# A change to a kernel

A Trainium2 kernel in raw Bass for eight cores. Each change is traced through the code before it is run; then its result is given, and at the end why.

## The inputs

From the reference program:

~~~python
D_MODEL = 1024
BATCH = 1
SEQ = 1024
DEPTH = 1
DEC_BATCH = 8
DEC_SEQ = 8
PAST_LEN = 8192
PAGE_SIZE = 128
D_MIX = D_MODEL
D_RG = D_MIX // 2
D_SG = D_MIX - D_RG
RG_HEADS = 8
RG_HEAD_DIM = D_RG // RG_HEADS
SG_HEADS = 8
SG_HEAD_DIM = D_SG // SG_HEADS
CHUNK = 128
CONV_W = 4
LRU_C = 8.0
D_FF = 4 * D_MODEL
D_IN = 2 * D_RG + 2 * D_SG
EPS = 1e-6
kernel_name = 'hymba_rglru_gmlp_decoder_step'
_drawn_inputs = setup_inputs
def setup_inputs(seed: int = 0) -> dict:
    key = jax.random.key(seed)
    ks = jax.random.split(key, 32)
    f32 = jnp.float32
    def nrm(k, shape, scale):
        return jax.random.normal(k, shape, f32) * scale
    p_lru = jax.random.uniform(ks[12], (DEPTH, D_RG), f32, 0.9, 0.999)
    return {
        'x_prompt': nrm(ks[0], (BATCH, SEQ, D_MODEL), 1.0),
        'x_sample': nrm(ks[1], (DEC_BATCH, DEC_SEQ, D_MODEL), 1.0),
        'c_prompt': nrm(ks[2], (BATCH, D_MODEL), 1.0),
        'c_sample': nrm(ks[3], (DEC_BATCH, D_MODEL), 1.0),
        'state_conv': nrm(ks[4], (DEPTH, DEC_BATCH, CONV_W - 1, D_RG), 1.0),
        'state_rglru': nrm(ks[5], (DEPTH, DEC_BATCH, D_RG), 0.5),
        'w_ada': nrm(ks[6], (DEPTH, D_MODEL, 6 * D_MODEL), 0.5 * D_MODEL ** -0.5),
        'b_ada': nrm(ks[7], (DEPTH, 6 * D_MODEL), 0.1),
        'g_mix': 1.0 + nrm(ks[8], (DEPTH, D_MODEL), 0.1),
        'g_ffn': 1.0 + nrm(ks[9], (DEPTH, D_MODEL), 0.1),
        'w_in': nrm(ks[10], (DEPTH, D_MODEL, D_IN), D_MODEL ** -0.5),
        'conv_w': nrm(ks[11], (DEPTH, CONV_W, D_RG), CONV_W ** -0.5),
        'conv_b': nrm(ks[13], (DEPTH, D_RG), 0.02),
        'w_ra': nrm(ks[14], (DEPTH, RG_HEADS, RG_HEAD_DIM, RG_HEAD_DIM), RG_HEAD_DIM ** -0.5),
        'b_ra': nrm(ks[15], (DEPTH, RG_HEADS, RG_HEAD_DIM), 0.02),
        'w_ri': nrm(ks[16], (DEPTH, RG_HEADS, RG_HEAD_DIM, RG_HEAD_DIM), RG_HEAD_DIM ** -0.5),
        'b_ri': nrm(ks[17], (DEPTH, RG_HEADS, RG_HEAD_DIM), 0.02),
        'lru_l': jnp.log(p_lru) - jnp.log1p(-p_lru),
        'ln_v_g': 1.0 + nrm(ks[18], (DEPTH, D_SG), 0.1),
        'ln_v_b': nrm(ks[19], (DEPTH, D_SG), 0.02),
        'w_s': nrm(ks[20], (DEPTH, SG_HEADS, CHUNK, CHUNK), 0.5 * CHUNK ** -0.5),
        'b_s': 1.0 + nrm(ks[21], (DEPTH, SG_HEADS, CHUNK), 0.1),
        'g_rg': 1.0 + nrm(ks[22], (DEPTH, D_RG), 0.1),
        'g_sg': 1.0 + nrm(ks[23], (DEPTH, D_SG), 0.1),
        'w_out': nrm(ks[24], (DEPTH, D_MIX, D_MODEL), D_MIX ** -0.5),
        'w_ff1': nrm(ks[25], (DEPTH, D_MODEL, D_FF), D_MODEL ** -0.5),
        'w_ff2': nrm(ks[26], (DEPTH, D_FF, D_MODEL), D_FF ** -0.5),
        'g_final': 1.0 + nrm(ks[27], (D_MODEL,), 0.1),
    }
def setup_inputs(seed=0):
    import zlib
    import numpy as np
    out = dict(_drawn_inputs(seed))
    spreads = {}
    factors = {'b_ra': 8.0, 'b_ri': 8.0, 'ln_v_g': 7.918, 'ln_v_b': 8.0}
    for name, (base, spread) in spreads.items():
        noise = np.random.default_rng([zlib.crc32(name.encode()), seed]).standard_normal(out[name].shape)
        drawn = base * np.exp(spread * noise) if base else spread * noise
        out[name] = __import__('jax').numpy.asarray(drawn.astype(out[name].dtype))
    for name, factor in factors.items():
        out[name] = (out[name] * factor).astype(out[name].dtype)
    return out
~~~

## The kernel

This version passes the check below. Parts that the changes do not touch are left out, as marked.

~~~python
from contextlib import ExitStack
import numpy as np
import concourse.bass as bass
import concourse.mybir as mybir
from concourse.bass_utils import run_bass_kernel_spmd
F32 = mybir.dt.float32
ALU = mybir.AluOpType
ACT = mybir.ActivationFunctionType
CORES = 8
P = 128
D = 1024
KD = D // P
SEQ = 1024
CHUNK = SEQ // CORES
TB = 8
OWN = CHUNK + TB
TOK = SEQ + TB
OWN0 = TOK - OWN
D_RG = D_SG = D // 2
JB = D_RG // P
D_FF = 4 * D
CONV_W = 4
HALO = CONV_W - 1
HEADS, HD = 8, 64
# ... lines 25 to 27 left out
SMP0 = SMP_HALO + HALO
ROW_W = SMP0 + TB + 2
# ... lines 30 to 33 left out
assert sum(n for _, n in SCAN_GROUPS) == SCAN_W and ROW_W >= SCAN_W + HALO
GROUPS = [(0, 344), (344, 344), (688, 346)]
SS_GROUPS = [(SEQ, TB), (0, 512), (512, 512)]
EXT = OWN + 2
LAST_PROMPT = SEQ - GROUPS[2][0]
N_ADA = 6 * KD
C_BADA, C_GMIX, C_GFFN, C_GFIN = 0, N_ADA, N_ADA + KD, N_ADA + 2 * KD
# ... lines 41 to 49 left out
ADA, TILES, STRIPS = 12, 4, 4
# ... lines 51 to 71 left out
ROW_STEPS, ROWS_X = 2, 3
V_NORMED = 8
def plan_banks():
# ... lines 75 to 78 left out
    def groups(name, banks):
        for g, bank in enumerate(banks):
            take((name, g), bank)
    def take_all(*takes):
        for name, bank in takes:
            take(name, bank)
# ... lines 85 to 93 stand in the diff
    groups("gr1", (4, 5, 6))
    groups("gi1", (7, 3, 4))
    take("adaR4", 5)
    groups("xr3", (0, 1, 2))
    take_all(("v0", 6), ("v1", 7), ("adaR5", 3))
    groups("gr2", (4, 5, 0))
    groups("gi2", (1, 2, 4))
    take_all(("u0", 6), ("u1", 7), ("vt", 5), ("vts", 0), ("adaR6", 3))
    groups("gr3", (1, 2, 4))
    groups("gi3", (5, 0, 1))
    take_all(("mixs", 2), ("mix", 3), ("adaR7", 4), ("adaR8", 0), ("ss_sg", 2), ("adaR9", 1))
    groups("out", (5, 6, 7))
    take_all(("ss_rg", 2), ("adaR10", 0), ("adaR11", 1), ("ss_x1", 2))
    groups("y", (0, 1, 2))
    take("ss_y", 7)
    return use
USE = plan_banks()
# ... lines 111 to 121 stand in the diff
    ln_d = dram("ln", [P, 2, D_SG])
    y_d = dram("y", [P, KD, OWN], "ExternalOutput")
    v_d = dram("v", [P, JB, OWN], "ExternalOutput")
    tails_d = dram("tails", [P, JB, 8], "ExternalOutput")
    with ExitStack() as ctx:
        sem = lambda name: ctx.enter_context(nc.semaphore(name))
        psum = [ctx.enter_context(nc.psum_tensor(f"bank{b}", [P, 512], F32)) for b in range(8)]
# ... lines 129 to 136 left out
        def new(name, shape, dt=F32):
            return at(name, shape, space(int(np.prod(shape))), dt)
# ... lines 139 to 141 left out
        w_xr = at("w_xr_sb", [2, KD, D_RG // 2], off_xr)
        off_hm = space(KD * (TOK + 2))
        hm = at("hm", [KD, TOK + 2], off_hm)
        over_w_xr, over_hm = at("over_w_xr", [PIECE], off_xr), at("over_hm", [2, PIECE], off_hm)
        slots = [ring[:, n, :] for n in range(RING)] + [over_w_xr[:, :], over_hm[:, 0, :], over_hm[:, 1, :]]
        rstd_x = new("rstd_x", [TOK])
        off_t = [space(ROWS_X * ROW_W)] + [space(2 * ROW_W) for _ in range(4)]
        row = at("row", [ROWS_X, ROW_W], off_t[0])
        xc, rr, ig, aa = (at(n, [2, ROW_W], o) for n, o in zip(("xc", "rr", "ig", "aa"), off_t[1:]))
        squares_x = [t[:, b, 0:TOK] for t in (rr, aa) for b in range(2)] + [ig[:, 1, 0:TOK]]
        ss_x = ig[:, 0, 0:TOK]
        sq_x = lambda k: squares_x[(k - 1) % 5] if k > 0 else ss_x
# ... lines 154 to 160 left out
        x1 = new("x1", [KD, OWN])
        RG = new("RG", [JB, OWN])
        vT = new("vT", [JB, OWN])
        SG = new("SG", [JB, OWN])
        off_v_tok = space(2 * D_SG)
        v_tok = at("v_tok", [2, D_SG], off_v_tok)
        sq_sg = at("sq_sg", [JB, OWN], off_v_tok)
        sq_rg = new("sq_rg", [JB, OWN])
# ... lines 169 to 174 stand in the diff
        gates = new("gates_sb", [2, JB, P])
        wsT = new("wsT", [HEADS, CHUNK])
        bs = new("bs_sb", [JB, OWN])
        ln = new("ln_sb", [2, D_SG])
        ones = new("ones", [P])
        ada_t = new("ada_t", [2, P])
        ident = new("ident", [P])
        eps = new("eps", [1])
        tails = new("tails_sb", [JB, 8])
        rs = new("rs", [5, OWN])
        shift = new("shift", [4 * JB, 2])
        bn, mv, v_std = new("bn", [2, 6]), new("mv", [2, 2]), new("v_std", [2])
        lam = new("lam", [7, JB])
        decay, decay_n = new("decay", [JB]), new("decay_n", [JB])
        full = [sem(f"bank{b}_full") for b in range(8)]
# ... lines 190 to 199 stand in the diff
            y_full x2_done y_ready""".split()
        S = {n: sem(n) for n in names}
        slot_of = lambda name: SLOT[AT[name]]
# ... lines 203 to 208 stand in the diff
            kind, i = name
            if kind == "ada":
                when_full(eng, f"adaR{i}")
            elif kind == "out":
                when_full(eng, ("out", 1 + i))
            elif kind == "ff":
                eng.wait_ge(S["ff2_done"], i + 1)
            else:
                when_full(eng, f"{kind}1")
        def claim(pe, name):
            bank, turn = USE[name]
            if turn > 0:
                pe.wait_ge(free[bank], turn)
            return psum[bank]
        def when_full(eng, name):
            bank, turn = USE[name]
            eng.wait_ge(full[bank], turn + 1)
            return psum[bank]
        def when_read(eng, name):
            bank, turn = USE[name]
            eng.wait_ge(free[bank], turn + 1)
        full_of = lambda name: full[USE[name][0]]
        free_of = lambda name: free[USE[name][0]]
# ... lines 232 to 237 left out
        T_XR, T_YG, T_V, T_U = (JB * i for i in range(4))
        block = ctx.enter_context(nc.Block())
        @block.sync
        def _(sp):
            def load(i):
                before = [n for n in range(i) if SLOT[n] == SLOT[i]]
                if before:
                    piece_read(sp, ORDER[before[-1]])
                elif SLOT[i] == RING:
                    when_full(sp, ("xr3", 2))
                elif SLOT[i] > RING:
                    when_full(sp, "u1")
                to = slots[SLOT[i]]
                if ORDER[i][0] != "ff":
                    sp.dma_start(to, pieces_d[i]).then_inc(slot_in[SLOT[i]], 16)
                else:
                    half = PIECE // 2
# ... lines 255 to 274 stand in the diff
            sp.dma_start(wsT[:], ws_d).then_inc(S["ws_in"], 16)
            sp.dma_start(ln[:], ln_d).then_inc(S["ln_in"], 16)
            sp.dma_start(bs[:], bs_d).then_inc(S["bs_in"], 16)
            for i in range(7, len(ORDER)):
                load(i)
            for h in range(2):
                sp.wait_ge(S["y_ready"], h + 1)
                sp.dma_start(y_d[:, 4 * h:4 * h + 4, :], y_out[:, 4 * h:4 * h + 4, :]).then_inc(S["y_stored"], 16)
            sp.wait_ge(S["y_stored"], 32)
            sp.wait_ge(S["v_stored"], 16)
            sp.wait_ge(S["tails_stored"], 16)
        @block.gpsimd
        def _(pool):
# ... lines 288 to 290 left out
            g.memset(ident[:], 0.0).then_inc(S["consts_set"], 1)
# ... lines 292 to 295 left out
            def halo(j):
                if j >= ROWS_X:
                    pool.wait_ge(S["term_done"], j - ROWS_X + 1)
                g.memset(row[:, j % ROWS_X, 0:HALO], 0.0).then_inc(S["halo_done"], 1)
                g.memset(row[:, j % ROWS_X, SMP0 + TB:ROW_W], 0.0).then_inc(S["halo_done"], 1)
                g.tensor_copy(row[:, j % ROWS_X, SMP_HALO:SMP0], par[:, C_STATE + HALO * j:C_STATE + HALO * j + HALO]
                              ).then_inc(S["halo_done"], 1)
            def keep_rows(j):
                pool.wait_ge(S["row_step"], ROW_STEPS * (j + 1))
                g.tensor_copy(tails[:, j, 0:HALO], row[:, j % ROWS_X, SMP_HALO - HALO:SMP_HALO])
                g.tensor_copy(tails[:, j, HALO:2 * HALO], row[:, j % ROWS_X, SMP0 + TB - HALO:SMP0 + TB]).then_inc(S["row_kept"], 1)
            def gate_input(j):
                b = j % 2
                when_read(pool, (f"gi{j}", 2))
                g.tensor_tensor(ig[:, b, 0:SCAN_W], ig[:, b, 0:SCAN_W], xc[:, b, 0:SCAN_W], ALU.mult
                                ).then_inc(S["ix_done"], 1)
            def keep_state(j):
                b = j % 2
                pool.wait_ge(S["scan_done"], j + 1)
                g.tensor_copy(tails[:, j, 6:7], rr[:, b, SEQ - 1:SEQ])
                g.tensor_copy(tails[:, j, 7:8], rr[:, b, SCAN_SMP + TB - 1:SCAN_SMP + TB]).then_inc(S["h_tail"], 1)
            g.tensor_copy(hm[:, :, SEQ:TOK], par[:, C_XS:C_XS + KD * TB].rearrange("p (k t) -> p k t", k=KD)
# ... lines 318 to 326 stand in the diff
            keep_rows(2)
            gate_input(0)
            gate_input(1)
# ... lines 330 to 342 left out
            for i in range(3):
                o0, o1 = 3 * i, min(3 * i + 3, KD)
                pool.wait_ge(S["x1_done"], o1)
                g.tensor_tensor(sq_own[:, o0:o1, :], x1[:, o0:o1, :], x1[:, o0:o1, :], ALU.mult).then_inc(S["x_out_sq"], 1)
        @block.tensor
# ... lines 348 to 356 stand in the diff
                    for e in range(STRIPS):
                        last = mm(bank[32 * e:32 * e + 32, 0:P], silu[:, k, :], w[:, k, e, :],
# ... lines 359 to 377 stand in the diff
                bank = claim(pe, ("ss_x", i))
                mm(bank[:, 0:n], ones[:], ss_x[:, c:c + n], start=True, stop=True).then_inc(full_of(("ss_x", i)), 1)
            def gate_products(j, q):
                if j == 0 and q == 0:
                    pe.wait_ge(S["gates_in"], 16)
                pe.wait_ge(S["tap_done"], HALO * (j + 1))
                name = ("gr", "gi")[q]
                for i, (c, n) in enumerate(SCAN_GROUPS):
                    bank = claim(pe, (f"{name}{j}", i))
                    mm(bank[:, 0:n], gates[:, q, j, :], xc[:, j % 2, c:c + n], start=True, stop=True
                       ).then_inc(full_of((f"{name}{j}", i)), 1)
# ... lines 389 to 394 stand in the diff
                    o = 2 * h + q
                    for k in range(KD):
                        last = mm(bank[:, EXT * q:EXT * q + EXT], w[:, k, P * o:P * o + P], hm[:, k, OWN0:TOK + 2],
                                  start=k == 0, stop=k == KD - 1)
                last.then_inc(full_of(f"{name}{h}"), 1)
            def v_by_token(use, c, n):
                pe.wait_ge(S["v_done"], 2 * JB)
                bank = claim(pe, use)
                for j in range(JB):
                    last = nc.tensor.transpose(bank[0:n, P * j:P * j + P], vT[:, j, c:c + n], ident[:])
                last.then_inc(full_of(use), 1)
            def mix_tokens(use, i, n):
# ... lines 407 to 409 left out
                for h in range(HEADS):
                    e, j = h % 2, h // 2
                    last = mm(bank[HD * e:HD * e + HD, n * j:n * j + n], v_tok[0:n, i, HD * h:HD * h + HD],
                              wsT[0:n, h, 0:n], start=True, stop=True)
                last.then_inc(full_of(use), 1)
            def sum_own(use, squares, tiles, ready):
                bank = claim(pe, use)
                for k in range(tiles):
                    if k in ready:
                        pe.wait_ge(*ready[k])
                    last = mm(bank[:, 0:OWN], ones[:], squares[:, k, :], start=k == 0, stop=k == tiles - 1)
# ... lines 421 to 440 stand in the diff
                gate_products(j, 0)
                gate_products(j, 1)
            ada_rows(4)
# ... lines 444 to 446 left out
            ada_rows(5)
# ... lines 448 to 462 left out
            def project_out(k0, ready, o0=0, o1=KD):
                pe.wait_ge(ready, JB)
                for o in range(o0, o1):
# ... lines 466 to 471 left out
                    for k in range(k0, k0 + JB):
                        last = mm(bank[:, OWN * (o % 3):OWN * (o % 3) + OWN], w[:, k, P * (o % 4):P * (o % 4) + P],
                                  merged[:, k, :], start=k == JB and o % 3 == 0, stop=k == JB - 1, skip_group_check=True)
                    if k0 == 0 and (o % 3 == 2 or o == KD - 1):
                        last.then_inc(full_of(("out", o // 3)), 1)
# ... lines 477 to 482 left out
            def ff_in(b):
# ... lines 484 to 494 left out
                for c, k in order:
# ... lines 496 to 498 left out
                    last = mm(psum[3 + b % 2][:, EXT * c:EXT * c + EXT], w[:, k, P * c:P * c + P], hf[:, k, :],
                              start=k == 0 and (b > 0 or c == 0), stop=k == KD - 1, skip_group_check=b == 0)
                last.then_inc(S["ff1_done"], 1)
            def ff_out(b):
# ... lines 503 to 507 left out
                for o in range(KD):
# ... lines 509 to 511 left out
                    for c in range(2):
                        last = mm(psum[i][:, OWN * q:OWN * q + OWN], w[:, c, P * o:P * o + P],
                                  hidden[:, b % 2, c, :], start=b == 0 and c == 0 and q == 0,
                                  stop=final and c == 1, skip_group_check=True)
                    if final:
                        last.then_inc(S["y_full"], 1)
                if not final:
                    last.then_inc(S["ff2_done"], 1)
# ... lines 520 to 527 left out
        def _(act):
            s = nc.scalar
            act.dma_start(par[:], par_d).then_inc(S["par_in"], 16)
            act.wait_ge(S["cond_in"], 16)
# ... lines 532 to 559 stand in the diff
            def gate_values(j):
                b = j % 2
                if j >= 2:
                    act.wait_ge(S["rg_done"], j - 1)
                    act.wait_ge(S["h_tail"], j - 1)
                for name, dst, bias in (("gr", rr, C_BRA), ("gi", ig, C_BRI)):
                    for i, (c, n) in enumerate(SCAN_GROUPS):
                        bank = when_full(act, (f"{name}{j}", i))
                        s.activation(dst[:, b, c:c + n], bank[:, 0:n], ACT.Sigmoid, bias=par_at(bias + j)
                                     ).then_inc(free_of((f"{name}{j}", i)), 1)
            def decays(j):
# ... lines 571 to 573 left out
                act.wait_ge(S["lam_step"], LAM_STEPS)
# ... lines 575 to 579 left out
                act.wait_ge(S["row_kept"], j + 1)
                act.wait_ge(S["tap_done"], HALO * (j + 1))
                s.activation(row[:, j % ROWS_X, 0:SCAN_W], aa[:, b, 0:SCAN_W], ACT.Square).then_inc(S["act_chain"], 1)
            def roots(j):
                act.wait_ge(S["a_kept"], 3 * j + 3)
                s.activation(row[:, j % ROWS_X, 0:SCAN_W], row[:, j % ROWS_X, 0:SCAN_W], ACT.Sqrt).then_inc(S["root_done"], 1)
# ... lines 586 to 593 left out
            def square_rg(j):
                act.wait_ge(S["rg_done"], j + 1)
                s.activation(sq_rg[:, j, :], RG[:, j, :], ACT.Square).then_inc(S["rg_sq"], 1)
# ... lines 597 to 609 left out
            for i, (r, use) in enumerate(((P, "vt"), (TB, "vts"))):
                bank = when_full(act, use)
                s.activation(v_tok[0:r, i, :], bank[0:r, 0:D_SG], ACT.Copy).then_inc(free_of(use), 1)
# ... lines 613 to 618 left out
            def root(use, n, d):
                bank = when_full(act, use)
                s.activation(rs[:, n, :], bank[:, 0:OWN], ACT.Sqrt, bias=eps[:], scale=1.0 / d).then_inc(free_of(use), 1)
            act.wait_ge(S["sg_done"], 2 * JB)
            s.activation(sq_sg[:], SG[:], ACT.Square).then_inc(S["sg_sq"], 1)
# ... lines 624 to 627 left out
            root("ss_rg", N_RG, D_RG)
            def squares(i):
                act.wait_ge(S["x2_done"], min(3 * i + 3, KD))
                s.activation(sq_own[:, 3 * i:min(3 * i + 3, KD), :], x1[:, 3 * i:min(3 * i + 3, KD), :], ACT.Square
# ... lines 632 to 638 stand in the diff
            for i in range(3):
                squares(i)
            root("ss_y", N_Y, D)
        @block.vector
        def _(dve):
            v = nc.vector
            v.memset(silu[:, :, 2:32], 0.0).then_inc(S["silu_ready"], 1)
            dve.wait_ge(S["silu_step"], 1)
            v.tensor_tensor(silu[:, :, 0:2], silu[:, :, 0:2], cond[:], ALU.mult).then_inc(S["silu_ready"], 1)
            dve.wait_ge(S["par_in"], 16)
            def add_square(k):
                dve.wait_ge(S["x_sq"], k + 1)
                if k > 1:
                    dve.wait_ge(S["x_sq_added"], k - 1)
                v.tensor_tensor(ss_x, ss_x, sq_x(k), ALU.add).then_inc(S["x_sq_added"], 1)
            def add_bias(i):
                bank = when_full(dve, f"adaR{i}")
                turned = ada_t[:, i % 2, :]
                v.transpose(turned, bank[:, 0:P]).then_inc(free_of(f"adaR{i}"), 1)
                when_read(dve, f"adaR{i}")
                v.tensor_tensor(ada[:, 4 * i:4 * i + TILES, :],
                                turned.rearrange("p (m r) -> p m r", m=TILES)[:, :, 0:2],
                                par[:, C_BADA + 4 * i:C_BADA + 4 * i + TILES].unsqueeze(2).to_broadcast([P, TILES, 2]),
                                ALU.add).then_inc(S["ada_ready"], 1)
                dve.wait_ge(S["ada_ready"], i + 1)
            def gain(dst, m, c, k0, k1):
                v.scalar_tensor_tensor(dst[:, k0:k1, :], ada[:, m:m + k1 - k0, :], 1.0,
                                       par[:, c + k0:c + k1].unsqueeze(2).to_broadcast([P, k1 - k0, 2]), ALU.add, ALU.mult
# ... lines 667 to 682 stand in the diff
            v.scalar_tensor_tensor(lam[:, 0, :], raw_l, -1.0, raw_l, ALU.mult, ALU.max).then_inc(S["lam_step"], 1)
            steps = [1]
            def step(ins):
                steps[0] += 1
                ins.then_inc(S["lam_step"], 1)
                dve.wait_ge(S["lam_step"], steps[0])
            u, num, s1, s2, ser, low = (lam[:, i, :] for i in (1, 2, 3, 4, 5, 6))
            dve.wait_ge(S["lam_exp"], 1)
# ... lines 691 to 693 left out
            step(v.tensor_tensor(s2, s1, s1, ALU.mult))
            step(v.tensor_scalar(ser, s2, 1.0 / 17.0, None, ALU.mult))
            for d in (15, 13, 11, 9, 7, 5, 3):
                step(v.scalar_tensor_tensor(ser, ser, 1.0 / d, s2, ALU.add, ALU.mult))
            step(v.scalar_tensor_tensor(ser, ser, 1.0, s1, ALU.add, ALU.mult))
            step(v.tensor_scalar(low, raw_l, 0.0, None, ALU.min))
            step(v.scalar_tensor_tensor(low, ser, -2.0, low, ALU.mult, ALU.add))
# ... lines 701 to 718 stand in the diff
                    bank = when_full(dve, (f"xr{j}", i))
                    c, n = GROUPS[i][0], GROUPS[i][1] if i < 2 else LAST_PROMPT
# ... lines 721 to 728 stand in the diff
                    v.tensor_scalar(row[:, j % ROWS_X, c:c + w], row[:, j % ROWS_X, c:c + w], shift[:, T_XR + j, n:n + 1], None, ALU.add
                                    ).then_inc(S["row_step"], 1)
            def scale_pair(name, h, dst, tile, scaled):
                dve.wait_ge(S["own_rstd"], 1)
                bank = pair(when_full(dve, f"{name}{h}"))
                v.tensor_copy(shift[:, tile + 2 * h:tile + 2 * h + 2, :], bank[:, :, OWN:EXT])
                v.tensor_tensor(dst[:, 2 * h:2 * h + 2, :], bank[:, :, 0:OWN],
                                rs[:, N_X, :].unsqueeze(1).to_broadcast([P, 2, OWN]), ALU.mult
                                ).then_inc(free_of(f"{name}{h}"), 1)
                when_read(dve, f"{name}{h}")
                dve.sem_inc(scaled, 1)
            def mask_row(j):
                dve.wait_ge(S["row_step"], ROW_STEPS * (j + 1))
                before = by_chunk(row[:, j % ROWS_X, :])[:, :, 0:HALO]
                v.tensor_tensor(before, before, par[:, C_KEEP:C_KEEP + CORES].unsqueeze(2).to_broadcast([P, CORES, HALO]),
                                ALU.mult).then_inc(S["row_masked"], 1)
            def taps(j):
                b = j % 2
                dve.wait_ge(S["row_masked"], j + 1)
                if j >= 2:
                    dve.wait_ge(S["ix_done"], j - 1)
                v.tensor_scalar(xc[:, b, 0:SCAN_W], row[:, j % ROWS_X, 0:SCAN_W], par_at(C_CW + CONV_W * j), par_at(C_CB + j),
                                ALU.mult, ALU.add).then_inc(S["first_tap_done"], 1)
                dve.wait_ge(S["first_tap_done"], j + 1)
                for k in range(1, CONV_W):
                    if k > 1:
                        dve.wait_ge(S["tap_done"], HALO * j + k - 1)
                    v.scalar_tensor_tensor(xc[:, b, 0:SCAN_W], row[:, j % ROWS_X, k:k + SCAN_W], par_at(C_CW + CONV_W * j + k),
                                           xc[:, b, 0:SCAN_W], ALU.mult, ALU.add).then_inc(S["tap_done"], 1)
            def scan_input(j):
                b = j % 2
                dve.wait_ge(S["act_chain"], 2 * j + 2)
                v.scalar_tensor_tensor(row[:, j % ROWS_X, 0:SCAN_W], row[:, j % ROWS_X, 0:SCAN_W], 1.0, rr[:, b, 0:SCAN_W],
                                       ALU.add, ALU.mult).then_inc(S["q_done"], 1)
                first_a = by_chunk(aa[:, b, :])[:, :, 0]
                v.tensor_tensor(first_a, first_a, par[:, C_KEEP:C_KEEP + CORES], ALU.mult).then_inc(S["a_kept"], 1)
                dve.wait_ge(S["q_done"], j + 1)
                first_q = by_chunk(row[:, j % ROWS_X, :])[:, :, 0]
                v.tensor_tensor(first_q, first_q, par[:, C_START:C_START + CORES], ALU.max).then_inc(S["a_kept"], 1)
# ... lines 768 to 780 left out
            def gate_branch(j):
                b = j % 2
                dve.wait_ge(S["scan_done"], j + 1)
                dve.wait_ge(S["gelu_done"], 2 * (j + 1))
                v.tensor_tensor(RG[:, j, 0:CHUNK], RG[:, j, 0:CHUNK], rr[:, b, SEQ - CHUNK:SEQ], ALU.mult)
                v.tensor_tensor(RG[:, j, CHUNK:OWN], RG[:, j, CHUNK:OWN], rr[:, b, SCAN_SMP:SCAN_SMP + TB], ALU.mult
# ... lines 787 to 798 stand in the diff
            scan_input(0)
            scan_input(1)
            for j in range(2):
                scan(j)
                gate_branch(j)
# ... lines 804 to 809 stand in the diff
            scan_input(2)
            for h in range(2):
                scale_pair("u", h, SG, T_U, S["u_scaled"])
            for i, (r, use) in enumerate(((P, "vt"), (TB, "vts"))):
                when_read(dve, use)
# ... lines 815 to 821 left out
            for i, r in enumerate((P, TB)):
                v.tensor_scalar(v_tok[0:r, i, :], v_tok[0:r, i, :], mv[0:r, i, 0:1], v_std[0:r, i:i + 1],
                                ALU.subtract, ALU.mult).then_inc(S["v_norm"], 1)
            dve.wait_ge(S["ln_in"], 16)
            for q, op in enumerate((ALU.mult, ALU.add)):
                for i, r in enumerate((P, TB)):
                    dve.wait_ge(S["v_norm"], 2 * q + i + 3)
                    v.tensor_tensor(v_tok[0:r, i, :], v_tok[0:r, i, :], ln[0:r, q, :], op).then_inc(S["v_norm"], 1)
# ... lines 830 to 833 left out
            for use, c, n in (("mixs", CHUNK, TB), ("mix", 0, CHUNK)):
                bank = when_full(dve, use)
                v.tensor_tensor(bs[:, :, c:c + n], bank[:, 0:JB * n].rearrange("p (j t) -> p j t", j=JB),
                                bs[:, :, c:c + n], ALU.add).then_inc(free_of(use), 1)
# ... lines 838 to 840 left out
            for j in range(JB):
                for c, t0, t1 in ((0, 0, CHUNK), (1, CHUNK, OWN)):
                    v.scalar_tensor_tensor(SG[:, j, t0:t1], SG[:, j, t0:t1], shift[:, T_U + j, c:c + 1], bs[:, j, t0:t1],
                                           ALU.add, ALU.mult).then_inc(S["sg_done"], 1)
# ... lines 845 to 852 left out
            def residual(src, o, gate, done):
                for c, t0, t1 in ((0, 0, CHUNK), (1, CHUNK, OWN)):
                    ins = v.scalar_tensor_tensor(x1[:, o, t0:t1], src[:, t0:t1], ada[:, gate + o, c:c + 1],
                                                 x1[:, o, t0:t1], ALU.mult, ALU.add)
                ins.then_inc(done, 1)
# ... lines 858 to 867 left out
            add_bias(9)
            gain(gain_f, SC_F + 4, C_GFFN, 4, 8)
            inverse("ss_rg", N_RG)
            dve.wait_ge(S["rg_done"], JB)
            normalise(RG, C_GRG, N_RG, 0, S["rg_gained"])
# ... lines 873 to 879 stand in the diff
                for o in range(o0, o1):
                    residual(bank[:, OWN * (o - o0):OWN * (o - o0) + OWN], o, GT_M, S["x1_done"])
                dve.wait_ge(S["x1_done"], o1)
                v.tensor_tensor(hf[:, o0:o1, CHUNK:OWN], x1[:, o0:o1, CHUNK:OWN],
                                gain_f[:, o0:o1, 1:2].to_broadcast([P, o1 - o0, TB]), ALU.mult).then_inc(S["hf_own_smp"], 1)
            add_bias(10)
            add_bias(11)
            dve.sem_inc(free_of(("out", 2)), 1)
            inverse("ss_x1", N_X1)
            for b in range(FF_BLOCKS):
# ... lines 890 to 903 left out
                v.scalar_tensor_tensor(hidden[:, b % 2, :, :], h, 0.0, h, ALU.max, ALU.mult).then_inc(S["hidden_done"], 1)
# ... lines 905 to 909 left out
            for k in range(KD):
                v.tensor_scalar(y_out[:, k, :], x1[:, k, :], par_at(C_GFIN + k), None, ALU.mult).then_inc(S["gained"], 1)
            inverse("ss_y", N_Y)
            for h in range(2):
                dve.wait_ge(S["gained"], KD + 4 * h + 4)
                half = y_out[:, 4 * h:4 * h + 4, :]
                v.tensor_tensor(half, half, rs[:, N_Y, :].unsqueeze(1).to_broadcast([P, 4, OWN]), ALU.mult
                                ).then_inc(S["y_ready"], 1)
    return nc
def kernel(x_prompt, x_sample, c_prompt, c_sample, state_conv, state_rglru, w_ada, b_ada, g_mix, g_ffn, w_in, conv_w,
           conv_b, w_ra, b_ra, w_ri, b_ri, lru_l, ln_v_g, ln_v_b, w_s, b_s, g_rg, g_sg, w_out, w_ff1, w_ff2, g_final):
    asc = lambda t: np.ascontiguousarray(np.asarray(t))
# ... lines 922 to 933 stand in the diff
            pieces[n, :, 0:PIECE // 2] = ff1[:, :, 256 * i:256 * i + 256].reshape(P, -1)
            pieces[n, :, PIECE // 2:PIECE] = ff2[:, 2 * i:2 * i + 2, :].reshape(P, -1)
        elif kind == "ada":
            tile = w_ada0[:, :, 512 * i:512 * i + 512].reshape(P, KD, TILES, STRIPS, P // STRIPS)
            pieces[n] = tile.transpose(0, 1, 3, 2, 4).reshape(P, -1)
        else:
            pieces[n] = wide[kind][:, :, 512 * i:512 * i + 512].reshape(P, -1)
    gates = np.zeros((P, 2, JB, P), np.float32)
# ... lines 942 to 945 left out
    ws = asc(w_s[0]).transpose(2, 0, 1)
    heads = np.repeat(asc(b_s[0]), HD, axis=0).reshape(JB, P, CHUNK).transpose(1, 0, 2)
    bs = np.concatenate([heads, heads[:, :, 0:TB]], axis=2)
    ln = np.stack([np.repeat(asc(t), P, axis=0) for t in (ln_v_g, ln_v_b)], axis=1)
# ... lines 950 to 952 left out
    in_maps = []
    for core in range(CORES):
# ... lines 955 to 957 left out
        x[SEQ:TOK] = asc(x_sample[core])
        x_t = x.T.reshape(KD, P, TOK).transpose(1, 0, 2)
        start = np.zeros((P, CORES), np.float32)
        start[:, CORES - 1 - core] = 1.0
        keep = np.ones((P, CORES), np.float32)
        keep[:, CORES - 1 - core] = 0.0
        par = np.concatenate(shared + [
# ... lines 965 to 972 stand in the diff
    v = [tokens(r[c]["v"]) for c in range(CORES)]
    tails = [tokens(r[c]["tails"]) for c in range(CORES)]
    last = CORES - 1
    return (np.concatenate([t[0:CHUNK] for t in y])[None], np.stack([t[CHUNK:OWN] for t in y]),
            tails[last][None, None, 0:HALO], tails[last][None, 6:7], v[last][None, None, 0:CHUNK],
            np.stack([t[HALO:2 * HALO] for t in tails])[None], np.stack([t[7] for t in tails])[None],
            np.stack([t[CHUNK:OWN] for t in v])[None])
~~~

## The check

Each version is built for the chip and then run in the instruction-level simulator with its race detector on. The run must end, and the outputs must be finite and agree with the reference within bounds. A version can fail by a data race, a semaphore race, a deadlock, NaN or inf, wrong values, a read of memory that it has not written, or a refusal by the build. The simulator fills memory that was never written with NaN and refuses most reads of bytes that still belong to an earlier tile.

## Change 1, to the kernel above

~~~diff
--- before.py
+++ after.py
@@ -85,9 +85,9 @@
     take("adaR0", 6)
     groups("xr0", (0, 1, 2))
     groups("xr1", (3, 4, 5))
-    take_all(("adaR1", 7), ("adaR2", 6), ("adaR3", 7))
-    groups("ss_x", (6, 7, 6))
-    take_all(("yg0", 7), ("yg1", 6))
+    take_all(("adaR1", 7), ("adaR2", 6))
+    groups("ss_x", (7, 6, 7))
+    take_all(("adaR3", 6), ("yg0", 7), ("xr_shift", 6), ("yg1", 6))
     groups("xr2", (0, 1, 2))
     groups("gr0", (3, 4, 5))
     groups("gi0", (6, 7, 3))
@@ -111,11 +111,11 @@
 def build_program():
     nc = bass.Bass("TRN2", target_bir_lowering=False)
     dram = lambda name, shape, kind="ExternalInput": nc.dram_tensor(name, shape, F32, kind=kind).ap()
-    x_d = dram("x", [P, KD, SEQ])
+    x_d = dram("x", [KD // 2, P, 2, SEQ])
     cond_d = dram("cond", [P, KD, 2])
     par_d = dram("par", [P, N_PAR])
     pieces_d = dram("pieces", [len(ORDER), P, PIECE])
-    w_xr_d = dram("w_xr", [2, P, KD, D_RG // 2])
+    w_xr_d = [dram("w_xr_first", [KD // 2, P, 2, D_RG // 2]), dram("w_xr_second", [P, KD, D_RG // 2])]
     gates_d = dram("gates", [P, 2, JB, P])
     ws_d = dram("ws", [P, HEADS, CHUNK])
     bs_d = dram("bs", [P, JB, OWN])
@@ -169,6 +169,7 @@
         par = new("par_sb", [N_PAR])
         cond = new("cond_sb", [KD, 2])
         silu = new("silu", [KD, 32])
+        shm = new("shm", [KD, 32])
         ada = new("ada", [N_ADA, 2])
         gain_m = new("gain_m", [KD, 2])
         gain_f = new("gain_f", [KD, 2])
@@ -190,10 +191,10 @@
         free = [sem(f"bank{b}_free") for b in range(8)]
         slot_in = [sem(f"slot_in{s}") for s in range(SLOTS)]
         slot_in_out = [sem(f"slot_in_out{s}") for s in range(SLOTS)]
-        x_in = [sem(f"x_in{i}") for i in range(KD // 2)]
+        x_in = [sem(f"x_in{k}") for k in (0, 1, 3, 5, 7)]
         w_xr_in = [sem(f"w_xr_in{i}") for i in range(KD // 2 + 1)]
         names = """cond_in par_in gates_in ws_in bs_in ln_in v_stored y_stored tails_stored consts_set ws_masked silu_step
-            silu_ready x_sq x_sq_added x_rstd x_scaled_even x_scaled_odd own_rstd row_step x1_copied smp_placed ada_ready gain_ready hm_smp lam_step lam_exp halo_done row_kept row_masked first_tap_done tap_done
+            silu_ready x_sq x_sq_added x_rstd x_scaled_even x_scaled_odd own_rstd row_step x1_copied smp_placed shm_cleared sh_placed xr_shift_ready ada_ready gain_ready hm_smp lam_step lam_exp halo_done row_kept row_masked first_tap_done tap_done
             ix_done decay_done act_chain q_done a_kept root_done term_done seeded scan_done rg_done h_tail v_stat
             v_std_done v_norm yg_scaled gelu_done v_scaled v_done u_scaled sg_done sg_sq rg_sq x_out_sq rs_done
             rg_gained sg_gained x1_done gained hf_own_smp hf_shift ff1_done ff_step hidden_done ff2_done
@@ -203,6 +204,8 @@
         turn_of = lambda name: SLOT[:AT[name]].count(slot_of(name))
         def piece(name):
             return slots[slot_of(name)].rearrange("p (k n) -> p k n", k=KD)
+        def x_landed(eng, k):
+            eng.wait_ge(x_in[k // 2 + 1 if k > 0 else 0], 16)
         def piece_landed(eng, name):
             eng.wait_ge(slot_in[slot_of(name)], 16 * (turn_of(name) + 1))
         def piece_read(eng, name):
@@ -255,20 +258,29 @@
                     sp.dma_start(to[:, 0:half], pieces_d[i, :, 0:half]).then_inc(slot_in[SLOT[i]], 16)
                     sp.dma_start(to[:, half:PIECE], pieces_d[i, :, half:PIECE]
                                  ).then_inc(slot_in_out[SLOT[i]], 16)
-            def load_w_xr(part, h, k0, k1):
-                sp.dma_start(w_xr[:, h, k0:k1], w_xr_d[h, :, k0:k1]).then_inc(w_xr_in[part], 16)
-            def load_x(i):
-                sp.dma_start(hm[:, 2 * i:2 * i + 2, 0:SEQ], x_d[:, 2 * i:2 * i + 2, :]).then_inc(x_in[i], 16)
+            def load_w_xr(part):
+                if part < KD // 2:
+                    sp.dma_start(w_xr[:, 0, 2 * part:2 * part + 2], w_xr_d[0][part]).then_inc(w_xr_in[part], 16)
+                else:
+                    sp.dma_start(w_xr[:, 1], w_xr_d[1]).then_inc(w_xr_in[part], 16)
+            def load_x(k0, k1):
+                sp.dma_start(hm[:, k0:k1, 0:SEQ], x_d[k0 // 2, :, k0 % 2:k0 % 2 + k1 - k0]).then_inc(x_in[k1 // 2], 16)
             sp.dma_start(cond[:], cond_d).then_inc(S["cond_in"], 16)
-            for i in range(3):
-                load(i)
-                load_x(i)
-                load_w_xr(i, 0, 2 * i, 2 * i + 2)
-            load_x(3)
-            load_w_xr(3, 0, 6, 8)
+            load(0)
+            load_x(0, 1)
+            load_w_xr(0)
+            load_x(1, 2)
+            load_x(2, 4)
+            load_w_xr(1)
+            load(1)
+            load_x(4, 6)
+            load_w_xr(2)
+            load_x(6, 8)
+            load_w_xr(3)
+            load(2)
             load(3)
             load(4)
-            load_w_xr(4, 1, 0, KD)
+            load_w_xr(4)
             sp.dma_start(gates[:], gates_d).then_inc(S["gates_in"], 16)
             load(5)
             load(6)
@@ -318,9 +330,11 @@
                           ).then_inc(S["smp_placed"], 1)
             for j in range(ROWS_X):
                 halo(j)
+            g.memset(shm[:], 0.0).then_inc(S["shm_cleared"], 1)
             pool.wait_ge(S["smp_placed"], 1)
             for i in range(KD // 2):
-                pool.wait_ge(x_in[i], 16)
+                x_landed(pool, 2 * i)
+                x_landed(pool, 2 * i + 1)
                 g.tensor_copy(x1[:, 2 * i:2 * i + 2, :], hm[:, 2 * i:2 * i + 2, OWN0:TOK]).then_inc(S["x1_copied"], 1)
             keep_rows(0)
             keep_rows(1)
@@ -348,9 +362,10 @@
         def _(pe):
             mm = nc.tensor.matmul
             pe.wait_ge(S["consts_set"], 4)
-            pe.wait_ge(S["silu_ready"], 2)
             def ada_rows(i):
                 bank = claim(pe, f"adaR{i}")
+                if i == 0:
+                    pe.wait_ge(S["silu_ready"], 2)
                 piece_landed(pe, ("ada", i))
                 w = slots[slot_of(("ada", i))].rearrange("p (k e n) -> p k e n", k=KD, e=STRIPS)
                 for k in range(KD):
@@ -359,19 +374,31 @@
                                   start=k == 0, stop=k == KD - 1)
                 last.then_inc(full_of(f"adaR{i}"), 1)
             def conv_input(js, ks, groups=(0, 1, 2)):
+                if js[0] >= 2:
+                    pe.wait_ge(S["sh_placed"], 4)
                 for k in ks:
                     pe.wait_ge(w_xr_in[k // 2 if js[0] < 2 else 4], 16)
                     pe.wait_ge(S["x_scaled_odd" if k % 2 else "x_scaled_even"], k // 2 + 1)
-                    if 2 in groups:
-                        pe.wait_ge(S["hm_smp"], 2 * (k // 2) + 2)
                     for j in js:
                         for i in groups:
                             c, n = GROUPS[i]
+                            if i == 2:
+                                pe.wait_ge(S["hm_smp"], k // 2 + 1)
+                                n = n if j >= 2 else n - 2
                             bank = claim(pe, (f"xr{j}", i)) if k == 0 else psum[USE[f"xr{j}", i][0]]
                             ins = mm(bank[:, 0:n], w_xr[:, j // 2, k, P * (j % 2):P * (j % 2) + P], hm[:, k, c:c + n],
                                      start=k == 0, stop=k == KD - 1)
                             if k == KD - 1:
                                 ins.then_inc(full_of((f"xr{j}", i)), 1)
+            def shift_rows():
+                bank = claim(pe, "xr_shift")
+                pe.wait_ge(S["sh_placed"], 4)
+                for k in range(KD):
+                    w = w_xr[:, 0, k, :].rearrange("p (j e n) -> p e j n", j=2, e=STRIPS)
+                    for e in range(STRIPS):
+                        last = mm(bank[32 * e:32 * e + 32, 0:64].rearrange("p (j n) -> p j n", j=2), shm[:, k, :], w[:, e],
+                                  start=k == 0, stop=k == KD - 1)
+                last.then_inc(full_of("xr_shift"), 1)
             def sum_x(i):
                 pe.wait_ge(S["x_sq_added"], KD - 1)
                 c, n = SS_GROUPS[i]
@@ -389,6 +416,7 @@
             def project_pair(name, h):
                 if h == 0:
                     piece_landed(pe, (name, 0))
+                    pe.wait_ge(S["sh_placed"], 4)
                 w = piece((name, 0))
                 bank = claim(pe, f"{name}{h}")
                 for q in range(2):
@@ -421,20 +449,24 @@
                 last.then_inc(full_of(use), 1)
             def own_input(k):
                 conv_input((0, 1), (k,))
+            def keep_busy(n):
+                for _ in range(n):
+                    mm(psum[7][:, 0:P], ident[:], ident[:], start=True, stop=True)
+            keep_busy(28)
             ada_rows(0)
-            own_input(0)
+            keep_busy(10)
+            for k in range(3):
+                own_input(k)
             ada_rows(1)
-            own_input(1)
-            own_input(2)
+            for k in range(3, 7):
+                own_input(k)
             ada_rows(2)
-            for k in range(3, 6):
-                own_input(k)
-            ada_rows(3)
             for i in range(3):
                 sum_x(i)
-            own_input(6)
+            ada_rows(3)
             own_input(7)
             project_pair("yg", 0)
+            shift_rows()
             project_pair("yg", 1)
             conv_input((2,), range(KD))
             for j in range(2):
@@ -532,28 +564,25 @@
             s.activation(silu[:, :, 0:2], cond[:], ACT.Sigmoid).then_inc(S["silu_step"], 1)
             act.wait_ge(S["lam_step"], 1)
             s.activation(lam[:, 1, :], lam[:, 0, :], ACT.Exp, scale=-1.0).then_inc(S["lam_exp"], 1)
-            def square_x(i):
-                act.wait_ge(x_in[i], 16)
+            def square_x(k):
+                x_landed(act, k)
                 act.wait_ge(S["smp_placed"], 1)
-                for k in (2 * i, 2 * i + 1):
-                    if k > 5:
-                        act.wait_ge(S["x_sq_added"], k - 5)
-                    s.activation(sq_x(k), hm[:, k, 0:TOK], ACT.Square).then_inc(S["x_sq"], 1)
+                if k > 5:
+                    act.wait_ge(S["x_sq_added"], k - 5)
+                s.activation(sq_x(k), hm[:, k, 0:TOK], ACT.Square).then_inc(S["x_sq"], 1)
             def scale_odd(i):
                 k = 2 * i + 1
                 act.wait_ge(S["x1_copied"], i + 1)
                 act.wait_ge(S["x_sq"], k + 1)
-                act.wait_ge(S["gain_ready"], i + 1)
+                act.wait_ge(S["gain_ready"], k // 4 + 1)
                 s.activation(hm[:, k, 0:SEQ], hm[:, k, 0:SEQ], ACT.Copy, scale=gain_m[:, k, 0:1]
                              ).then_inc(S["x_scaled_odd"], 1)
-            for i in range(3):
-                square_x(i)
+            for i in range(4):
+                square_x(2 * i)
+                square_x(2 * i + 1)
                 scale_odd(i)
-            square_x(3)
             act.wait_ge(S["consts_set"], 2)
             for i, (c, n) in enumerate(SS_GROUPS):
-                if i == 2:
-                    scale_odd(3)
                 bank = when_full(act, ("ss_x", i))
                 s.activation(rstd_x[:, c:c + n], bank[:, 0:n], ACT.Sqrt, bias=eps[:], scale=1.0 / D
                              ).then_inc(free_of(("ss_x", i)), 1)
@@ -632,7 +661,7 @@
                              ).then_inc(S["x_out_sq"], 1)
             act.wait_ge(S["h_tail"], JB)
             for k in range(KD):
-                act.wait_ge(S["gain_ready"], 5 if k < 4 else 6)
+                act.wait_ge(S["gain_ready"], 3 if k < 4 else 4)
                 act.wait_ge(S["x1_done"], k + 1)
                 s.activation(hf[:, k, 0:CHUNK], x1[:, k, 0:CHUNK], ACT.Copy, scale=gain_f[:, k, 0:1]).then_inc(S["gained"], 1)
             root("ss_x1", N_X1, D)
@@ -667,16 +696,22 @@
                                        ).then_inc(S["gain_ready"], 1)
             def mixer_gain(i):
                 add_bias(i)
-                gain(gain_m, 4 * i, C_GMIX, 2 * i, 2 * i + 2)
-                v.tensor_copy(hm[:, 2 * i:2 * i + 2, TOK:TOK + 2], ada[:, 4 * i + 2:4 * i + 4, :]).then_inc(S["hm_smp"], 1)
+                gain(gain_m, 4 * i, C_GMIX, 4 * i, 4 * i + 4)
+            def mixer_shift(i):
+                add_bias(i)
+                k = 4 * i - KD
+                v.tensor_copy(hm[:, k:k + 4, TOK:TOK + 2], ada[:, 4 * i:4 * i + 4, :]).then_inc(S["sh_placed"], 1)
+                dve.wait_ge(S["shm_cleared"], 1)
+                v.tensor_copy(shm[:, k:k + 4, 0:2], ada[:, 4 * i:4 * i + 4, :]).then_inc(S["sh_placed"], 1)
             def scale_even(i):
                 k = 2 * i
-                dve.wait_ge(S["gain_ready"], i + 1)
+                dve.wait_ge(S["gain_ready"], k // 4 + 1)
                 dve.wait_ge(S["x1_copied"], i + 1)
-                dve.wait_ge(S["x_sq"], k + 2)
+                dve.wait_ge(S["x_sq"], k + 1)
                 v.tensor_scalar(hm[:, k, 0:SEQ], hm[:, k, 0:SEQ], gain_m[:, k, 0:1], None, ALU.mult
                                 ).then_inc(S["x_scaled_even"], 1)
                 both = hm[:, k:k + 2, SEQ:TOK]
+                dve.wait_ge(S["x_sq"], k + 2)
                 v.tensor_tensor(both, both, gain_m[:, k:k + 2, 1:2].to_broadcast([P, 2, TB]), ALU.mult
                                 ).then_inc(S["hm_smp"], 1)
             raw_l = par[:, C_LRU:C_LRU + JB]
@@ -701,18 +736,37 @@
             step(v.tensor_scalar(decay[:], low, LRU_C, None, ALU.mult))
             step(v.tensor_scalar(decay_n[:], low, -LRU_C, None, ALU.mult))
             assert steps[0] == LAM_STEPS
-            for i, adds in enumerate(((1,), (2, 3), (4, 5, 6, 7))):
-                mixer_gain(i)
-                scale_even(i)
-                for k in adds:
-                    add_square(k)
-            mixer_gain(3)
+            mixer_gain(0)
+            scale_even(0)
+            add_square(1)
+            scale_even(1)
+            for k in (2, 3):
+                add_square(k)
+            mixer_gain(1)
+            scale_even(2)
+            for k in (4, 5):
+                add_square(k)
             scale_even(3)
-            for i, (c, n) in enumerate(SS_GROUPS):
+            for k in (6, 7):
+                add_square(k)
+            mixer_shift(2)
+            def invert_x(i):
+                c, n = SS_GROUPS[i]
                 when_read(dve, ("ss_x", i))
                 v.reciprocal(rstd_x[:, c:c + n], rstd_x[:, c:c + n]).then_inc(S["x_rstd"], 1)
+            invert_x(0)
+            invert_x(1)
+            mixer_shift(3)
+            invert_x(2)
             dve.wait_ge(S["x_rstd"], 3)
             v.tensor_copy(rs[:, N_X, :], rstd_x[:, OWN0:TOK]).then_inc(S["own_rstd"], 1)
+            def turn_shift():
+                bank = when_full(dve, "xr_shift")
+                v.transpose(ada_t[:, 0, 0:64], bank[:, 0:64]).then_inc(free_of("xr_shift"), 1)
+                when_read(dve, "xr_shift")
+                v.tensor_copy(shift[:, T_XR:T_XR + 2, :], ada_t[:, 0, 0:64].rearrange("p (j r) -> p j r", j=2)[:, :, 0:2]
+                              ).then_inc(S["xr_shift_ready"], 1)
+                dve.wait_ge(S["xr_shift_ready"], 1)
             def row_in(j):
                 dve.wait_ge(S["halo_done"], 3 * j + 3)
                 for i in range(3):
@@ -721,8 +775,11 @@
                     ins = v.tensor_tensor(row[:, j % ROWS_X, PROMPT0 + c:PROMPT0 + c + n], bank[:, 0:n], rstd_x[:, c:c + n], ALU.mult)
                     if i < 2:
                         ins.then_inc(free_of((f"xr{j}", i)), 1)
-                v.tensor_tensor(row[:, j % ROWS_X, SMP0:SMP0 + TB], bank[:, n:n + TB], rstd_x[:, SEQ:TOK], ALU.mult)
-                v.tensor_copy(shift[:, T_XR + j, :], bank[:, n + TB:n + TB + 2]).then_inc(free_of((f"xr{j}", 2)), 1)
+                ins = v.tensor_tensor(row[:, j % ROWS_X, SMP0:SMP0 + TB], bank[:, n:n + TB], rstd_x[:, SEQ:TOK], ALU.mult)
+                if j >= 2:
+                    ins = v.tensor_copy(shift[:, T_XR + j, :], bank[:, n + TB:n + TB + 2])
+                ins.then_inc(free_of((f"xr{j}", 2)), 1)
+            def shift_row(j):
                 for i in range(3):
                     when_read(dve, (f"xr{j}", i))
                 for n, (c, w) in enumerate(((PROMPT0, SEQ), (SMP0, TB))):
@@ -787,12 +844,16 @@
                                 ).then_inc(S["rg_done"], 1)
             for j in range(2):
                 row_in(j)
+            turn_shift()
+            for j in range(2):
+                shift_row(j)
                 mask_row(j)
             taps(0)
             for h in range(2):
                 scale_pair("yg", h, RG, T_YG, S["yg_scaled"])
             taps(1)
             row_in(2)
+            shift_row(2)
             mask_row(2)
             taps(2)
             add_bias(4)
@@ -804,6 +865,7 @@
             for h in range(2):
                 scale_pair("v", h, vT, T_V, S["v_scaled"])
             row_in(3)
+            shift_row(3)
             mask_row(3)
             taps(3)
             add_bias(5)
@@ -873,7 +935,7 @@
             dve.wait_ge(S["h_tail"], JB)
             dve.wait_ge(S["ada_ready"], 10)
             v.tensor_copy(hf[:, :, OWN:EXT], ada[:, SH_F:SH_F + KD, :]).then_inc(S["hf_shift"], 1)
-            dve.wait_ge(S["gain_ready"], 6)
+            dve.wait_ge(S["gain_ready"], 4)
             for i in range(3):
                 o0, o1 = 3 * i, min(3 * i + 3, KD)
                 bank = when_full(dve, ("out", i))
@@ -922,12 +984,13 @@
     cols = lambda t: asc(t).reshape(-1, P).T
     by_rows = lambda w: asc(w).reshape(-1, P, w.shape[-1]).transpose(1, 0, 2)
     w_in0, w_out0 = by_rows(w_in[0]), by_rows(w_out[0])
-    tiles = [t for k in range(0, KD, 2) for t in (KD + k, KD + k + 1, k, k + 1)] + list(range(2 * KD, N_ADA))
+    tiles = list(range(KD, 2 * KD)) + list(range(KD)) + list(range(2 * KD, N_ADA))
     w_ada0 = by_rows(w_ada[0]).reshape(P, KD, N_ADA, P)[:, :, tiles].reshape(P, KD, -1)
     ff1, ff2 = by_rows(w_ff1[0]), by_rows(w_ff2[0])
     wide = {"out": w_out0, "yg": w_in0[:, :, D_RG:2 * D_RG], "u": w_in0[:, :, 2 * D_RG:2 * D_RG + D_SG],
             "v": w_in0[:, :, 2 * D_RG + D_SG:]}
     w_xr = asc(w_in0[:, :, 0:D_RG].reshape(P, KD, 2, D_RG // 2).transpose(2, 0, 1, 3))
+    w_xr_first = asc(w_xr[0].reshape(P, KD // 2, 2, D_RG // 2).transpose(1, 0, 2, 3))
     pieces = np.empty((len(ORDER), P, PIECE), np.float32)
     for n, (kind, i) in enumerate(ORDER):
         if kind == "ff":
@@ -965,8 +1028,8 @@
             asc(state_conv[0, core]).reshape(HALO, JB, P).transpose(2, 1, 0).reshape(P, -1), cols(state_rglru[0, core]),
             keep, start, x_t[:, :, SEQ:TOK].reshape(P, -1)], axis=1)
         cond = np.stack([cols(c_prompt[0]), cols(c_sample[core])], axis=2)
-        in_maps.append({"x": asc(x_t[:, :, 0:SEQ]), "cond": asc(cond), "par": asc(par),
-                        "pieces": pieces, "w_xr": w_xr, "gates": gates, "ws": asc(ws), "bs": asc(bs), "ln": asc(ln)})
+        in_maps.append({"x": asc(x_t[:, :, 0:SEQ].reshape(P, KD // 2, 2, SEQ).transpose(1, 0, 2, 3)), "cond": asc(cond), "par": asc(par),
+                        "pieces": pieces, "w_xr_first": w_xr_first, "w_xr_second": asc(w_xr[1]), "gates": gates, "ws": asc(ws), "bs": asc(bs), "ln": asc(ln)})
     r = run_bass_kernel_spmd(build_program(), in_maps, core_ids=list(range(CORES))).results
     tokens = lambda t: t.transpose(2, 1, 0).reshape(t.shape[2], -1)
     y = [tokens(r[c]["y"]) for c in range(CORES)]
~~~

### Trace

**Step 1. The diff by hunk.**
- Bank plan: adaR3 moves to bank 6, ss_x to (7, 6, 7), and xr_shift is new on bank 6 before yg1.
- DRAM layouts: `x` becomes [4, P, 2, SEQ] and `w_xr` splits in two, with the host arrays to match.
- New SBUF `shm` [8, 32], 1 KiB. `x_in` becomes five semaphores. New semaphores are shm_cleared, sh_placed and xr_shift_ready.
- SP load order changes; Pool clears `shm` and waits through `x_landed`.
- PE: the silu wait moves; `conv_input` is narrower; `shift_rows` and `keep_busy` are new; the order changes.
- ACT squares one k at a time, and its gain thresholds change.
- DVE splits `mixer_gain`/`mixer_shift`, `row_in`/`shift_row`, and adds `turn_shift`. Host `tiles` is reordered.

**Step 2. Does the plan match PE issue order per bank?** PE issues adaR0(6), xr k=0..2, adaR1(7), xr k=3..6, adaR2(6), ss_x(7,6,7), adaR3(6), xr k=7, yg0(7), xr_shift(6), yg1(6). Bank 6 turns are adaR0=0, adaR2=1, ss_x1=2, adaR3=3, xr_shift=4, yg1=5. Bank 7 turns are adaR1=0, ss_x0=1, ss_x2=2, yg0=3. Each use has exactly one free increment: transpose for ada, Sqrt for ss_x, transpose for xr_shift, `scale_pair` for yg. Counts agree.

**Step 3. `keep_busy` writes `psum[7]` with no claim. Can that collide?** 28 matmuls run before ada_rows(0) and 10 after; the next bank 7 use is adaR1, turn 0. No other engine touches bank 7 until `full[7]` reaches 1, which adaR1's last matmul raises. The Trainium skill's PSUM page says matmuls start and complete in program order, so the dummy writes land first. adaR1's `start=k == 0` per quadrant overwrites, so dummy sums do not remain. The `ident` operand is behind `consts_set` 4, the same wait that guards its transpose use; its exact writers are partly in left-out lines. No collision.

**Step 4. Loads and landing.** `load_x(0,1)` raises x_in[0], (1,2) x_in[1], (2,4) x_in[2], (4,6) x_in[3], (6,8) x_in[4]. `x_landed` maps k=0→0, 1→1, 2,3→2, 4,5→3, 6,7→4. Slices `x_d[0,:,0:1]`, `x_d[0,:,1:2]`, `x_d[1,:,0:2]` fit their destinations. One DMA per semaphore, so 16 means landed. The host transposes (1,0,2,3) give exactly these layouts. All first-half x and w_xr loads precede load(2), so a slot wait in a later load cannot hold them back.

**Step 5. Gains and tiles.** `tiles` puts 8..15 (scale) first, then 0..7 (shift). `mixer_gain(1)` therefore reads ada[4:8] into gain_m[4:8]; `mixer_shift(3)` has k=4 and copies ada[12:16] to hm[:, 4:8, TOK:]. The bias column order is built in left-out lines, which cannot be read here. Mixer gains now raise gain_ready to 2, and the two gain_f calls make 3 and 4, as the new waits ask.

**Step 6. The ACT/DVE/PE cycle.**
- First trip: ACT squares 0 and 1; scale_odd(0) needs gain_ready 1, which needs adaR0, which needs only silu and piece 0.
- DVE scale_even(0) writes hm[:,0,0:SEQ] after x_sq 1. Its `both` write includes k=1's sample columns, and `dve.wait_ge(S["x_sq"], k + 2)` stands before it. ACT's scale_odd covers only 0:SEQ, so the two writers are disjoint.
- Middle: DVE's adds 2 and 3 need x_sq 4. PE k=2 needs scale_even(1), placed before mixer_gain(1), so ada_rows(1) is reachable. ACT scale_odd(2) then gets gain_ready 2.
- Last: square 6 overwrites rr block 0 after x_sq_added 1; square 7 waits for 2. Both adds occurred earlier. scale_even(3) needs x_sq 7 and 8. ACT scale_odd(3) comes before its ss_x waits, and PE k=7 needs only that.

No cycle through here.

**Step 7. The sums and shifts.** sum_x needs x_sq_added 7, raised before mixer_shift(2). sum_x(1) needs adaR2 freed by mixer_shift(2), whose adaR2 PE has already issued. sum_x(2) waits for ACT's first Sqrt. ada_rows(3) needs free[6]=3, from ACT's second Sqrt; DVE's invert_x(0), (1), mixer_shift(3), invert_x(2) follow that availability. yg0 needs free[7]=3 and sh_placed 4, both reachable.

**Step 8. Does anything read the shift columns early?** For js=(0,1), group 2 has n=344, so 688+344=1032=TOK and columns 1032..1033 are not read. For j≥2 and project_pair, `sh_placed` 4 is awaited; each mixer_shift contributes two increments. hm_smp now totals 4; the visible waits ask for k//2+1, at most 4.

**Step 9. `shift_rows` arithmetic.** Output row 32e+r, column 32j+n sums shm[k,r] times w column 128j+32e+n. The rearrange `"p (j e n) -> p e j n"` with n=32 gives [P,2,32] as moving, 64 columns; stationary is [128,32]. Each e starts in its own quadrant, so `start=k == 0` clears only that one. Columns 2..31 of shm are zeros from Pool, and the copies wait on shm_cleared. DVE's 32×32 blocks put channel 128j+32e+n at partition 32e+n, column 32j+r; `[:, :, 0:2]` picks prompt and sample. The operands fit TensorE and VectorE rules.

**Step 10. `turn_shift` hazards.** ada_t[:,0] was last used by add_bias(2), which waited on ada_ready. The transpose is awaited through free[6]≥5 before the copy, and the copy through xr_shift_ready before shift_row and add_bias(4). PE's yg1 waits free[6]=5; DVE reaches turn_shift after row_in(0) and (1), needing only xr products issued earlier.

**Step 11. `row_in`/`shift_row`.** For j<2 the sample multiply raises free of group 2; the prompt multiply before it carries no increment, but VectorE is strict FIFO and shift_row waits all three groups before reading. Could gr0's ACT free of bank 3 satisfy shift_row(1)'s wait of 1? gr0 needs taps(0), which comes after shift_row(1) on DVE, so only row_in(1) can. For j≥2 the shift copy carries the increment, preceding shift_row's read. row_step remains two per row for mask_row and keep_rows.

**Step 12. Weighing.** No visible fault was established. The riskiest new access is the strip-wise shift product read back by DVE; `when_full(dve, "xr_shift")`, free[6]≥5 and `dve.wait_ge(S["xr_shift_ready"], 1)` close it. The unclaimed bank 7 writes close by PE order and adaR1's full count. Residual risk is in the left-out lines: bias order, 1 KiB more space, a hidden hm_smp wait. The forecast is a pass.

Verdict before the run: it passes the check (chance of passing: 88 in 100).

### Result

The version passed the check.

## Why change 1 passed

A near version read memory that it had not written, or went out of bounds:

~~~text
RuntimeError: Attempt to read data for sbuf tensor hm_45 (id: 8) accessed memory that's partially uninitialized
~~~

From that version to this one:

~~~diff
--- before.py
+++ after.py
@@ -206,5 +206,5 @@
             return slots[slot_of(name)].rearrange("p (k n) -> p k n", k=KD)
         def x_landed(eng, k):
-            eng.wait_ge(x_in[(k + 1) // 2], 16)
+            eng.wait_ge(x_in[k // 2 + 1 if k > 0 else 0], 16)
         def piece_landed(eng, name):
             eng.wait_ge(slot_in[slot_of(name)], 16 * (turn_of(name) + 1))
~~~

The most breakable place is the map from a row of `hm` to its landing semaphore. `load_x` raises `x_in[k1 // 2]`, so the five loads (0,1), (1,2), (2,4), (4,6), (6,8) raise x_in[0] to x_in[4]. `x_landed` now waits for `x_in[k // 2 + 1 if k > 0 else 0]`: 0, 1, 2, 2, 3, 3, 4, 4 for k = 0 to 7, which is the load that writes each row.

The near version's `x_in[(k + 1) // 2]` gives 0, 1, 1, 2, 2, 3, 3, 4. Rows 2, 4 and 6 then wait for the load before their own. Pool stayed covered, since it also waits for row 2i + 1; `square_x(k)` on ACT waits for its own row alone and then reads `hm[:, k, 0:TOK]`. The sample columns are there after `smp_placed`, the prompt columns are not, which fits "partially uninitialized" on `hm_45`. The message names no row or instruction; the likely first reader is `square_x(2)`.

The deciding rule is the Trainium skill's: only the full 16 of a DMA's completion count means that all its data has landed. Each x load here has a semaphore of its own, so a full count on one load says nothing of the next. The map itself is in the code.

On a chip. No chip run of this version is shown, and a pass in the simulator leaves that open.

The trace in hindsight. Step 4 decided it: it recounted both sides of the map, and each row meets its own load. It did not name `square_x` as the reader that waits for no other row's load.

Step 6 has two slips. "PE k=7 needs only that" is false: it also waits for `hm_smp` 4, raised by `scale_even(3)`, and for `w_xr_in[3]`. "needs only silu and piece 0" is false: `consts_set` 4 stands before `ada_rows(0)`. All of these come without PE's later work, so no cycle follows. Step 10's "needing only xr products issued earlier" likewise leaves out `halo_done`, which `row_in` waits for; Pool's `halo(0)` and `halo(1)` raise it with no wait of their own.

Step 12 ranked the shift product as riskiest; the near fault lay in step 4's map. Step 5's bias order and the first of its two `gain_f` increments rest on left-out lines; the pass settles these, the space and any hidden `hm_smp` wait, for the simulator.

To carry over. When a load is split unevenly over several DMA semaphores, tabulate for every index the semaphore its load raises and the one its reader waits for, and test the reader that waits for a single index.
